# A change to a kernel

A Trainium2 kernel in Tile for eight cores. Each change is traced through the code before it is run; then its result is given, and at the end why.

## The inputs

From the reference program:

~~~python
D_MODEL = 1024
BATCH = 1
SEQ = 256
DEPTH = 1
DEC_BATCH = 1
DEC_SEQ = 2048
PAST_LEN = 512
GRID_W = 64
N_HEADS = 4
HEAD_DIM = 64
V_DIM = 2 * HEAD_DIM
ATTN_WIDTH = N_HEADS * V_DIM
QK_WIDTH = N_HEADS * 2 * HEAD_DIM
N_FOUR_GROUPS = 4
FOUR_GROUP = 128
FOUR_WIDTH = N_FOUR_GROUPS * FOUR_GROUP
PROJ_WIDTH = 2 * QK_WIDTH + ATTN_WIDTH + FOUR_WIDTH
MIX_WIDTH = ATTN_WIDTH + FOUR_WIDTH
D_FF = 4 * D_MODEL
ROPE_BASE = 10000.0
ROPE_AXIS_DIM = HEAD_DIM // 2
Q_BLOCK = 128
EPS = 1e-6
kernel_name = "hybrid_diffattn_fnet_prefix_dit_step"
_drawn_inputs = setup_float32
def setup_float32(seed: int = 0) -> dict:
    key = jax.random.key(0)
    ks = jax.random.split(key, 24)
    f32 = jnp.float32
    nrm = lambda k, shape, s: (jax.random.normal(k, shape, f32) * s)
    return {
        'x_prompt': nrm(ks[0], (BATCH, SEQ, D_MODEL), 1.0),
        'x_sample': nrm(ks[1], (DEC_BATCH, DEC_SEQ, D_MODEL), 1.0),
        'c': nrm(ks[2], (DEC_BATCH, D_MODEL), 1.0),
        'cache_k': nrm(ks[3], (DEC_BATCH, DEPTH, PAST_LEN, N_HEADS, 2, HEAD_DIM), 1.0),
        'cache_v': nrm(ks[4], (DEC_BATCH, DEPTH, PAST_LEN, N_HEADS, V_DIM), 1.0),
        'c_ctx': nrm(ks[5], (D_MODEL,), 1.0),
        'w_mod': nrm(ks[6], (DEPTH, D_MODEL, 6 * D_MODEL), 0.5 * D_MODEL ** -0.5),
        'b_mod': nrm(ks[7], (DEPTH, 6 * D_MODEL), 0.02),
        'norm1_g': 1.0 + nrm(ks[8], (DEPTH, D_MODEL), 0.02),
        'w_in': nrm(ks[9], (DEPTH, D_MODEL, PROJ_WIDTH), D_MODEL ** -0.5),
        'q_norm_g': 1.0 + nrm(ks[10], (DEPTH, HEAD_DIM), 0.02),
        'k_norm_g': 1.0 + nrm(ks[11], (DEPTH, HEAD_DIM), 0.02),
        'lambda_q1': nrm(ks[12], (DEPTH, HEAD_DIM), 0.1),
        'lambda_k1': nrm(ks[13], (DEPTH, HEAD_DIM), 0.1),
        'lambda_q2': nrm(ks[14], (DEPTH, HEAD_DIM), 0.1),
        'lambda_k2': nrm(ks[15], (DEPTH, HEAD_DIM), 0.1),
        'subln_g': 1.0 + nrm(ks[16], (DEPTH, V_DIM), 0.02),
        'w_four': nrm(ks[17], (DEPTH, N_FOUR_GROUPS, FOUR_GROUP, FOUR_GROUP), FOUR_GROUP ** -0.5),
        'w_out': nrm(ks[18], (DEPTH, MIX_WIDTH, D_MODEL), MIX_WIDTH ** -0.5),
        'norm2_g': 1.0 + nrm(ks[19], (DEPTH, D_MODEL), 0.02),
        'w1': nrm(ks[20], (DEPTH, D_MODEL, D_FF), D_MODEL ** -0.5),
        'w2': nrm(ks[21], (DEPTH, D_FF, D_MODEL), D_FF ** -0.5),
    }
def setup_float32(seed=0):
    import zlib
    import numpy as np
    out = dict(_drawn_inputs(seed))
    spreads = {}
    factors = {'cache_k': 4.783,
     'cache_v': 4.024,
     'norm1_g': 3.117,
     'q_norm_g': 8.0,
     'k_norm_g': 2.759,
     'lambda_q1': 8.0,
     'lambda_k1': 3.667,
     'lambda_q2': 64.0,
     'lambda_k2': 8.0,
     'subln_g': 23.943,
     'norm2_g': 6.17}
    for name, (base, spread) in spreads.items():
        noise = np.random.default_rng([zlib.crc32(name.encode()), seed]).standard_normal(out[name].shape)
        drawn = base * np.exp(spread * noise) if base else spread * noise
        out[name] = __import__('jax').numpy.asarray(drawn.astype(out[name].dtype))
    for name, factor in factors.items():
        out[name] = (out[name] * factor).astype(out[name].dtype)
    return out
def setup_inputs():
    return {k: jnp.asarray(v).astype(jnp.bfloat16) for k, v in setup_float32(0).items()}
~~~

## The kernel

This version passes the check below. Parts that the changes do not touch are left out, as marked.

~~~python
import math
import numpy as np
import ml_dtypes
from concourse import mybir
import concourse.bass as bass
from concourse.masks import make_identity
BF = mybir.dt.bfloat16
F32 = mybir.dt.float32
HF = mybir.dt.float16
ACTF = mybir.ActivationFunctionType
OP = mybir.AluOpType
AX = mybir.AxisListType
G8 = [list(range(8))]
EPS = 1e-6
LAM_INIT = 0.8 - 0.6 * math.exp(-0.3 * 0)
# ... lines 16 to 32 left out
        for par in range(2):
# ... lines 34 to 70 left out
def kernel(tc, ins, outs):
# ... lines 72 to 84 left out
    with contextlib.ExitStack() as st:
        P = st.enter_context(tc.sbuf_pool(name="cst", bufs=1))
        W = st.enter_context(tc.sbuf_pool(name="wk", bufs=2))
        PS = st.enter_context(tc.psum_pool(name="ps", bufs=2))
# ... lines 89 to 93 left out
        KB = 1024
        W4 = {"pT": (0, 3), "ac": (6144, 2), "oo": (10304, 2), "to": (12352, 2), "sqo": (13376, 2), "on": (14400, 2), "rl": (10400, 2)}
        def R4T(shape, dt, name):
            off, bufs = W4[name]
            return R4.tile(shape, dt, name=name, tag=name, offset=off, bufs=bufs)
        place = {
            "win": (R1, 0), "wm": (R1, 32 * KB), "xt": (R1, 44 * KB), "xp": (R1, 48 * KB), "xo": (R1, 52 * KB),
            "xpT": (R1, 54 * KB), "hT": (R1, 58 * KB), "hpT": (R1, 62 * KB), "snd_kq": (R1, 66 * KB),
            "snd_v": (R1, 72 * KB), "snd_f": (R1, 76 * KB),
            "wo": (R1, 64 * KB), "hid": (R1, 64 * KB), "rx_yp": (R1, 16 * KB), "ysp": (R1, 32 * KB),
            "dft": (R2, 0), "rx_kq": (R2, 16 * KB), "rx_v": (R2, 22 * KB), "rx_f": (R2, 26 * KB),
            "Ke0": (R2, 30 * KB), "Ke1": (R2, 35 * KB), "VE": (R2, 47 * KB),
            "Qe0": (R2, 42 * KB), "Qe1": (R2, 44 * KB), "feo": (R2, 52 * KB + 512), "eo0": (R2, 56 * KB + 512),
            "eo1": (R2, 58 * KB + 512), "rx_kv": (R2, 60 * KB + 512),
            "mixT": (R3, 9216), "bm": (R1, 80 * KB), "cr": (R1, 80 * KB + 1536), "vr": (R1, 80 * KB + 1792), "rope": (R2, 46 * KB), "snd_a": (R3, 13824), "rx_a": (R3, 13824 + 2048),
            "snd_c": (R3, 0), "rx_c": (R3, 2560), "x2T": (R3, 0),
        }
        place.update({"h2": (R4, 0), "sq2": (R4, 4640), "rb2": (R4, 9248)})
        for j_ in range(8):
            place[f"w1_{j_}"] = (R1, 8 * KB * j_)
            place[f"w2_{j_}"] = (R2, 8 * KB * j_)
        def T(shape, dt=BF, name=None):
            if name in place:
                pl, off = place[name]
                return pl.tile(shape, dt, name=name, tag=name, offset=off)
            return P.tile(shape, dt, name=name, tag=name)
        def tmp(shape, dt, name):
            off = {"sq": 0, "sqp": 40 * KB, "kn": 54 * KB, "t1": 56 * KB, "t2": 58 * KB, "qn": 54 * KB,
                   "sqh": 40 * KB, "lnh": 36 * KB, "rst": 32 * KB}[name]
            pl = R3 if name == "sq" else R1 if name in ("sqh", "lnh", "rst") else R2
            return pl.tile(shape, dt, name=name, tag=name, offset=off, bufs=1 if name == "sqp" else 2)
        PE_ = mybir.EngineType.PE
        ident = T([128, 128], BF, "ident")
        make_identity(nc, ident[:])
        ones = T([128, 128], BF, "ones")
        v.memset(ones[:], 1.0)
        epsT = T([128, 1], F32, "epsT")
        v.memset(epsT[:], EPS)
        ident16 = T([128, 128], HF, "ident16")
        v.tensor_copy(ident16[:], ident[:])
        def rsqrt(out_ap, in_ap, inv_n):
            ln = W.tile([128, 288], F32, name="ln", tag="ln")
            n = in_ap.free_size()
            s.activation(ln[:, 0:n], in_ap, ACTF.Ln, scale=inv_n, bias=epsT[:])
            s.activation(out_ap, ln[:, 0:n], ACTF.Exp, scale=-0.5)
        dma = nc.sync.dma_start
        dma2 = nc.scalar.dma_start
        xt = T([128, 2, 1024], BF, "xt")
        dma(out=xt[:], in_=ins["x_sample"][0].rearrange("(i r) d -> i r d", r=2))
        cr = T([16, 128], BF, "cr")
        dma2(out=cr[0:8, :], in_=ins["c"][0].rearrange("(k p) -> k p", p=128))
        dma2(out=cr[8:16, :], in_=ins["c_ctx"][:].rearrange("(k p) -> k p", p=128))
        bm = T([1, 768], BF, "bm")
        dma2(out=bm[:], in_=ins["b_mod"][:, :])
        wm = T([128, 8, 768], BF, "wm")
        wmd = ins["w_mod"][0].rearrange("(k p) n -> p k n", p=128)
        for j in range(2):
            dma(out=wm[:, 4 * j:4 * j + 4, :], in_=wmd[:, 4 * j:4 * j + 4, :])
        vr = T([19, 128], BF, "vr")
        dma2(out=vr[0:8, :], in_=ins["norm1_g"][0].rearrange("(k p) -> k p", p=128))
        dma2(out=vr[8:16, :], in_=ins["norm2_g"][0].rearrange("(k p) -> k p", p=128))
        dma2(out=vr[16:17, :], in_=ins["subln_g"][:, :])
        for j, nm in enumerate(("q_norm_g", "k_norm_g")):
            dma2(out=vr[17 + j:18 + j, :].rearrange("a (m d) -> a m d", m=2), in_=ins[nm][0:1, :].unsqueeze(1).to_broadcast([1, 2, 64]))
        win = T([128, 8, 2048], BF, "win")
        wind = ins["w_in"][0].rearrange("(k p) n -> p k n", p=128)
        def load_sec(sec):
            dma(out=win[:, :, sec * 512:(sec + 1) * 512], in_=wind[:, :, sec * 512:(sec + 1) * 512])
        load_sec(1)
        rope = T([128, 2, 256], HF, "rope")
# ... lines 164 to 170 stand in the diff
        Qe = [T([65, 1024], HF, f"Qe{m}") for m in range(2)]
        Ke = [T([65, 2560], HF, f"Ke{m}") for m in range(2)]
        Qpe = [T([65, 128], HF, f"Qpe{m}") for m in range(2)]
        Kpe = [T([65, 256], HF, f"Kpe{m}") for m in range(2)]
        for m in range(2):
            v.memset(Kpe[m][64:65, :], 1.0)
        mb = T([128, 2, 64], HF, "mb")
        v.memset(mb[:], 0.0)
        xT = T([128, 8, 288], BF, "xT")
        xpT = T([128, 8, 256], BF, "xpT")
        def transpose_rows(src, np_, dst, cp):
            pt = PS.tile([128, 1024], BF, name="tp", tag="tp", bufs=2)
            ptv_ = pt[:, 0:8 * np_].rearrange("p (k n) -> p k n", k=8)
            for k in range(8):
                t.transpose(ptv_[:, k, :], src[:, k * 128:(k + 1) * 128], ident[0:np_, 0:np_])
            cp(dst, ptv_)
        hT = T([128, 8, 256], HF, "hT")
        hpT = T([128, 8, 256], HF, "hpT")
        def norm_a(src):
            sq = tmp([128, 8, 288], BF, "sq")
# ... lines 191 to 197 stand in the diff
            rsqrt(rb[:, 0:256], pst[:, 0:256], 1.0 / 1024)
            hn = tmp([128, 8, 288], HF, "sq")
            v.tensor_tensor(hn[:, :, 0:256], src[:, :, 0:256], rb[:, 0:256].unsqueeze(1).to_broadcast([128, 8, 256]), op=OP.mult)
            return hn
        def norm_c(hn, dst, c):
# ... lines 203 to 209 stand in the diff
        ct = T([128, 16], F32, "ct")
        v.tensor_copy(ct[:], ptv[:, 0:16])
        ev = T([128, 16], F32, "ev")
        s.activation(ev[:], ct[:], ACTF.Exp, scale=-1.0)
        v.tensor_scalar(ev[:], ev[:], 1.0, None, op0=OP.add)
        v.reciprocal(ev[:], ev[:])
        sil = T([128, 8, 2], BF, "sil")
        v.tensor_tensor(sil[:].rearrange("p k c -> p c k"), ct[:].rearrange("p (c k) -> p c k", c=2),
                        ev[:].rearrange("p (c k) -> p c k", c=2), op=OP.mult)
        for j in range(2):
            transpose_rows(xt[:, j, :], 128, xT[:, :, j * 128:(j + 1) * 128], v.tensor_copy if j else s.copy)
        sqx = norm_a(xT)
        pm = PS.tile([128, 512], F32, name="mm", tag="mm", bufs=2)
# ... lines 223 to 226 left out
        for j in range(6):
            t.matmul(pm[:, 2 * j:2 * j + 2], lhsT=bm[0:1, j * 128:(j + 1) * 128], rhs=ones[0:1, 0:2],
# ... lines 229 to 231 left out
        hx = norm_b(xT, sqx)
        for m in range(2):
            v.memset(Ke[m][64:65, :], 1.0)
        ptv = PS.tile([128, 1024], BF, name="tp", tag="tp", bufs=2)
        t.transpose(ptv[:, 0:19], vr[:, :], ident[0:19, 0:19])
        vt = T([128, 19], F32, "vt")
# ... lines 238 to 242 left out
        xp = T([128, 2, 1024], BF, "xp")
        ck = T([128, 4, 128], BF, "ck")
        VE = T([128, 20, 130], BF, "VE")
# ... lines 246 to 254 left out
        dma(out=xp[:, 0, :], in_=xpd[bass.ds(half, 1), :, :].squeeze(0))
        dma(out=xp[:, 1, :], in_=xpd[bass.ds(1 - half, 1), :, :].squeeze(0))
        load_sec(2)
        load_sec(3)
        dma(out=ck[:], in_=ins["cache_k"][0, 0].rearrange("(t p) a m d -> p t (a m d)", p=128))
        dma(out=VE[:, 0:4, 0:128], in_=ins["cache_v"][0, 0].rearrange("(t p) a e -> p t (a e)", p=128))
# ... lines 261 to 264 left out
        gq = T([128, 2, 64], BF, "gq")
        dma(out=gq[:, 0, :], in_=ins["q_norm_g"][0:1, :].to_broadcast([128, 64]))
        dma(out=gq[:, 1, :], in_=ins["k_norm_g"][0:1, :].to_broadcast([128, 64]))
        lq = T([128, 4, 64], BF, "lq")
# ... lines 269 to 271 left out
        dma(out=dch[:], in_=dch_d[:, :].rearrange("p (a b) -> p a b", a=2))
        wf = T([128, 128], BF, "wf")
        dma(out=wf[:], in_=ins["w_four"][0, 0])
        dftp = T([128, 2, 256], BF, "dftp")
        dma(out=dftp[:], in_=dftp_d[bass.ds(half, 1), :, :].squeeze(0).rearrange("p (a b) -> p a b", a=2))
        dft = T([128, 2, 2, 4, 512], BF, "dft")
        dma(out=dft[:], in_=dft_d[bass.ds(half, 1), :, :].squeeze(0).rearrange("p (a b c d) -> p a b c d", a=2, b=2, c=4))
# ... lines 279 to 281 left out
        modv = mods[:].rearrange("p r (j c) -> p (r j) c", c=2)
        A1 = T([128, 8, 2], F32, "A1")
        A2 = T([128, 8, 2], F32, "A2")
        def scales(dst, o, go):
            v.tensor_scalar(dst[:], modv[:, o:o + 8, :], 1.0, None, op0=OP.add)
            v.tensor_tensor(dst[:], dst[:], vt[:, go:go + 8].unsqueeze(2).to_broadcast([128, 8, 2]), op=OP.mult)
        scales(A1, 8, 0)
        norm_c(hx, hT, 0)
        snd_kq = T([128, 8, 384], HF, "snd_kq")
        rx_kq = T([128, 8, 384], HF, "rx_kq")
        snd_v = T([128, 8, 256], BF, "snd_v")
        rx_v = T([128, 8, 256], BF, "rx_v")
        snd_f = T([128, 8, 256], BF, "snd_f")
        rx_f = T([128, 8, 256], BF, "rx_f")
        kqv = snd_kq[:].rearrange("p (h x) f -> p h x f", x=2)
# ... lines 297 to 299 left out
        def qk_a(sec, hp):
            if sec == 1:
                pk_ = PS.tile([128, 2, 512], F32, name="sTk", tag="sT", bufs=2)
                pk_ = pk_[:, 0, :]
            else:
                pk_ = PS.tile([128, 512], F32, name="mm", tag="mm", bufs=2)
                pk_ = pk_[:]
            qk_ps[sec, hp] = pk_
            for h in range(2):
                c0 = sec * 512 + (2 * hp + h) * 128
# ... lines 310 to 316 stand in the diff
            ssb = PS.tile([128, 512], F32, name="tpr", tag="tp", bufs=2)
            t.matmul(ssb[:], lhsT=bones[:], rhs=qk_st[sec, hp][:], start=True, stop=True)
            lnh = tmp([128, 512], F32, "lnh")
            s.activation(lnh[:], ssb[:], ACTF.Ln, scale=1.0 / 64, bias=epsT[:])
            rst = tmp([128, 512], F32, "rst")
            s.activation(rst[:], lnh[:], ACTF.Exp, scale=-0.5)
            kn = tmp([128, 512], HF, "kn")
            v.scalar_tensor_tensor(kn[:], qk_ps[sec, hp], gcol[:, sec:sec + 1], rst[:],
                                   op0=OP.mult, op1=OP.mult)
            t1 = tmp([128, 512], HF, "t1")
            v.tensor_tensor(h2v(t1[:]), h2v(kn[:]), rope[:, 0:1, :].to_broadcast([128, 2, 256]), op=OP.mult)
            qk_st[sec, hp] = (kn, t1)
        def qk_c(sec, hp):
            kn, t1 = qk_st[sec, hp]
            pr = PS.tile([128, 512], F32, name="tpr", tag="tp", bufs=2)
            t.matmul(pr[:], lhsT=rot[:], rhs=kn[:], start=True, stop=True)
            t2 = tmp([128, 512], HF, "t2")
            v.tensor_tensor(h2v(t2[:]), h2v(pr[:]), rope[:, 1:2, :].to_broadcast([128, 2, 256]), op=OP.mult)
# ... lines 335 to 354 stand in the diff
                cc.remote_dma_broadcast_einops(rb_, sb, remote_sem=r0, **kw)
                cc.wait_inc(r0, 16, acquire=[rb_])
        A2A = dict(rearrange="R p S f -> S p R f")
        AG = dict(repeat="R p f -> S p R f")
        gqf = T([128, 2, 64], F32, "gqf")
        gtab = T([128, 4, 64], F32, "gtab")
        qkp = T([128, 2, 256], HF, "qkp")
        VEp = T([128, 2, 130], BF, "VEp")
        fpr = T([128, 2, 128], BF, "fpr")
        KTp = T([128, 2, 128], HF, "KTp")
        QTp = T([128, 128], HF, "QTp")
        snd_kv = T([128, 256], BF, "snd_kv")
# ... lines 367 to 373 stand in the diff
            sq_ = tmp([128, 8, 64], F32, "sqp")
            pg_ = pp[:, 0:256].rearrange("p (h d) -> p h d", h=4)
            s.activation(sq_[:, 0:4, :], pg_, ACTF.Square)
            s.copy(VEp[:, j, 0:128], pp[:, 256:384])
            s.copy(fpr[:, j, :], pp[:, 384:512])
            ss = W.tile([128, 8], F32, name="ssh", tag="ssh")
            v.reduce_sum(ss[:, 0:4], sq_[:, 0:4, :], axis=AX.X)
            rs = W.tile([128, 8], F32, name="rsh", tag="rsh")
            rsqrt(rs[:, 0:4], ss[:, 0:4], 1.0 / 64)
            qn = tmp([128, 8, 64], HF, "qn")
            v.tensor_tensor(qn[:, 0:4, :], pg_, rs[:, 0:4].unsqueeze(2).to_broadcast([128, 4, 64]), op=OP.mult)
            v.tensor_tensor(qkp[:, j, :].rearrange("p (h d) -> p h d", h=4), qn[:, 0:4, :], gtab[:], op=OP.mult)
            if j == 0:
                v.tensor_copy(snd_kv[:, 0:128], qkp[:, 0, 128:256])
                v.tensor_copy(snd_kv[:, 128:256], VEp[:, 0, 0:128])
        def prompt_tr():
            pt = PS.tile([128, 1024], HF, name="tp", tag="tp", bufs=2)
            for j in range(2):
                t.transpose(pt[:, j * 128:(j + 1) * 128], qkp[:, j, 128:256], ident16[:])
# ... lines 393 to 398 left out
        KTc = T([128, 512], HF, "KTc")
# ... lines 400 to 402 left out
        rx_c = T([128, 8, 160], BF, "rx_c")
        nlam = T([128, 1], F32, "nlam")
        sub = T([128, 1], F32, "sub")
        def max_unit(qsel, ch, out):
            w = ch[0].free_size()
            sp = PS.tile([128, 2, 2, 256], F32, name="sT", tag="sT", bufs=2)
# ... lines 409 to 412 left out
        def put_max(mx, nqt, Q0, Q1):
            v.tensor_scalar(mb[:, 0:nqt, :].rearrange("p q (a b) -> p q a b", a=2)[:, :, :, 0], mx, -1.0, None, op0=OP.mult)
            tpm = PS.tile([128, 1024], HF, name="tp", tag="tp", bufs=2)
            for qt in range(nqt):
                t.transpose(tpm[0:64, qt * 128:(qt + 1) * 128], mb[:, qt, :], ident16[:])
            v.tensor_copy(Q0, tpm[0:1, 0:nqt * 128])
            v.tensor_copy(Q1, tpm[32:33, 0:nqt * 128])
        def scores(q, q0, nqt, K, k0):
            wq = nqt * 128
            sT = PS.tile([128, 2, 2, 256], F32, name="sT", tag="sT", bufs=2)
# ... lines 423 to 437 left out
        def finish(acc, nqt, dests, st_):
# ... lines 439 to 449 left out
            for qt in range(nqt):
                to = R4T([128, 128], F32, "to")
                v.tensor_scalar(to[:], ac[:, qt, 129:257], rz[:, qt, 1:2], None, op0=OP.mult)
                v.scalar_tensor_tensor(oo[:, qt, :], ac[:, qt, 0:128], rz[:, qt, 0:1], to[:], op0=OP.mult, op1=OP.add)
                sqo = R4T([128, 128], F32, "sqo")
                s.activation(sqo[:], oo[:, qt, :], ACTF.Square, accum_out=sso[:, qt:qt + 1])
            on = R4T([128, 2, 128], BF, "on")
            def mid():
              if st_ is not None:
                v.tensor_scalar(st_[:, :, 2], sso[:, 0:nqt], 3e38, None, op0=OP.is_le)
              rso = W.tile([128, 2], F32, name="rso", tag="rso")
              rsqrt(rso[:, 0:nqt], sso[:, 0:nqt], 1.0 / 128)
              for qt in range(nqt):
                v.tensor_scalar(on[:, qt, :], oo[:, qt, :], rso[:, qt:qt + 1], None, op0=OP.mult)
            def tail():
                po = PS.tile([128, 1024], BF, name="tp", tag="tp", bufs=2)
                for qt in range(nqt):
                    t.transpose(po[:, qt * 128:(qt + 1) * 128], on[:, qt, :], ident[:])
                for qt in range(nqt):
                    d, shp = dests[qt]
                    src = po[:, qt * 128:(qt + 1) * 128]
                    if shp:
                        src = src.rearrange("p (o i) -> p o i", o=shp)
                    v.tensor_scalar(d, src, sub[:], None, op0=OP.mult)
# ... lines 474 to 511 stand in the diff
        mxs = [T([128, 2, 2], F32, f"mxs{b}") for b in range(2)]
        mxf = T([128, 2, 2, 5], F32, "mxf")
        def qsel(b, qt):
            return [rx_kq[m * 64:(m + 1) * 64, 2 * b + qt, 256:384] for m in range(2)]
        def qrow(b):
# ... lines 517 to 544 stand in the diff
        feo = T([128, 2, 4, 2, 128], BF, "feo")
        eo = [T([128, 2, 2, 256], BF, f"eo{p}") for p in range(2)]
        pst_ = {}
        def f_ch():
            pg = PS.tile([128, 512], F32, name="tpr", tag="tp", bufs=2)
            for j in range(2):
                t.matmul(pg[:, j * 128:(j + 1) * 128], lhsT=dch[:, j, :], rhs=wf[:], start=True, stop=True)
            for j in range(4):
                v.tensor_scalar(gm[:, j, :], pg[:, (j // 2) * 128:(j // 2 + 1) * 128], 1.0 if j % 2 == 0 else -1.0, None, op0=OP.mult)
        def f_p1():
            pf = PS.tile([128, 512], F32, name="tpr", tag="tp", bufs=2)
# ... lines 556 to 558 left out
        def f_p2():
            pf2 = PS.tile([128, 512], F32, name="tpr", tag="tp", bufs=2)
# ... lines 561 to 563 left out
        def f_eo():
            rfv = rx_f[:].rearrange("p r (a e) -> p r a e", a=2)
            v.tensor_tensor(feo[:, 0], rfv[:, 0:4], rfv[:, 4:8], op=OP.add)
            v.tensor_tensor(feo[:, 1], rfv[:, 0:4], rfv[:, 4:8], op=OP.subtract)
            v.tensor_copy(gt[:], feo[0:1, 1, 0, 0, 0:1])
        def f_n(p, e):
            pe = PS.tile([128, 512], F32, name="tpr", tag="tp", bufs=2)
            for c in range(4):
                t.matmul(pe[:], lhsT=feo[:, p, c, e, :], rhs=dft[:, p, e, c, :], start=(c == 0), stop=(c == 3))
            v.tensor_copy(eo[p][:, e].rearrange("p a b -> p (a b)"), pe[:])
        def f_mix(p):
            py = PS.tile([128, 512], F32, name="tpr", tag="tp", bufs=2)
            for lh in range(2):
                oc, os_ = (0, 3) if lh == 0 else (1, 2)
                o = py[:, lh * 256:(lh + 1) * 256]
                t.matmul(o, lhsT=gm[:, 0, :], rhs=eo[p][:, 0, 0, :], start=True, stop=False)
                t.matmul(o, lhsT=gm[:, 3, :], rhs=eo[p][:, 0, 1, :], start=False, stop=False)
                t.matmul(o, lhsT=gm[:, oc, :], rhs=eo[p][:, 1, 0, :], start=False, stop=False)
                t.matmul(o, lhsT=gm[:, os_, :], rhs=eo[p][:, 1, 1, :], start=False, stop=True)
            v.tensor_copy(snd_c[:, :, p * 64:(p + 1) * 64], py[:].rearrange("p (r i) -> p r i", r=8))
        def p_s():
            max_unit([QTp[m * 64:(m + 1) * 64, :] for m in range(2)],
                     [KTp[m * 64:(m + 1) * 64].rearrange("p a b -> p (a b)") for m in range(2)], mxp[:, 0, :])
        def p_put():
            put_max(mxp[:], 1, Qpe[0][64:65, :], Qpe[1][64:65, :])
        def p_sc():
            pst_["p"] = scores([q[:] for q in Qpe], 0, 1, [k[:] for k in Kpe], 0)
        def p_av():
            acc = [PS.tile([128, 512], F32, name="tpr", tag="tp", bufs=2)]
            weigh(acc, pst_["p"], 1, VEp, 0, 2)
            pst_["m"], pst_["t"] = finish(acc, 1, [(snd_c[:, :, 128:144], 8)], None)
        def p_t():
            transpose_rows(xo[:, :], 32, xT[:, :, 256:288], v.tensor_copy)
            pst_["t"]()
        def p_m():
            pst_["m"]()
        def c_send():
            send(snd_c[:], rx_c[:], "c", A2A)
        def attend(full, st_, fill):
            steps = [(b, k0) for b in range(4) for k0 in range(0, 20, 2)]
            todo = {}
            def units(b, at):
                for qt in range(2):
# ... lines 607 to 610 left out
                    else:
                        todo.setdefault(at + 2 * qt, []).append(
                            lambda qt=qt: max_unit(qsel(b, qt), chunks[0], mxs[b % 2][:, qt, :]))
                if full:
                    todo.setdefault(at + 3, []).append(lambda: v.reduce_max(mxs[b % 2][:], mxf[:], axis=AX.X))
                todo.setdefault(at + 5, []).append(lambda: put_max(mxs[b % 2][:], 2, *qrow(b)))
# ... lines 617 to 623 left out
            for at, f in fill:
                todo.setdefault(at, []).append(f)
            acc, prev = None, None
            def back(b, k0, pT, at):
                nonlocal acc
                if k0 == 0:
                    acc = [PS.tile([128, 512], F32, name="mm", tag="mm", bufs=2) for _ in range(2)]
                weigh(acc, pT, 2, VE, k0, 20)
                if k0 == 18:
                    md, tl = finish(acc, 2, [(snd_a[:, 2 * b + qt, :], 0) for qt in range(2)],
                                st_[:, 2 * b:2 * b + 2, :] if st_ is not None else None)
                    if b < 3:
                        todo.setdefault(at + 2, []).append(md)
# ... lines 637 to 642 stand in the diff
                for f in todo.get(at, []):
                    f()
                if prev is not None:
                    back(*prev, at)
# ... lines 647 to 665 stand in the diff
        for hd in range(4):
            dma(out=ko[:, hd], in_=rxk[:, hd, :, 0:128])
            dma(out=vo[:, hd], in_=rxk[:, hd, :, 128:256])
        W2 = [T([128, 4, 1024], BF, f"w2_{j}") for j in range(2)]
        def load_w2(j):
# ... lines 671 to 735 stand in the diff
            pp = PS.tile([128, 512], F32, name="mlp", tag="mm" if f % 2 else "tp", bufs=2)
            for k in range(8):
                t.matmul(pp[:, 0:290], lhsT=W1[f // 4][:, k, (f % 4) * 128:(f % 4 + 1) * 128], rhs=h2[:, k, :],
                         start=(k == 0), stop=(k == 7))
            return pp
        def w1_ev(f, pp):
            bi = W.tile([128, 2], F32, name="bi", tag="bi")
            v.tensor_copy(bi[:], pp[:, 288:290])
            rl = R4T([128, 288], F32, "rl")
            v.tensor_tensor(rl[:], pp[:, 0:288], rb2[:], op=OP.mult)
# ... lines 746 to 759 stand in the diff
        def w2_mm(dm, a0, a1, tag):
            pp = PS.tile([128, 512], F32, name="mlp", tag=tag, bufs=2)
            for k in range(32):
                t.matmul(pp[:, 0:a1 - a0], lhsT=W2[k // 4][:, k % 4, dm * 128:(dm + 1) * 128], rhs=hid[:, k, a0:a1],
                         start=(k == 0), stop=(k == 31))
            return pp
        def w2_ev(pp, dm, a0, a1, ys_dst):
            yT = W.tile([128, 288], BF, name="yT", tag="yT")
            for (b0, b1, c) in ((a0, min(a1, 256), 0), (256, a1, 1)):
                if b0 < b1:
                    v.scalar_tensor_tensor(yT[:, b0:b1], pp[:, b0 - a0:b1 - a0], modv[:, 40 + dm, c:c + 1], x2T[:, dm, b0:b1],
                                           op0=OP.mult, op1=OP.add)
            po = PS.tile([128, 1024], BF, name="sTy", tag="sT", bufs=2)
            n = 0
            for b0 in range(a0, min(a1, 256), 128):
                t.transpose(po[:, n * 128:(n + 1) * 128], yT[:, b0:b0 + 128], ident[:])
                n += 1
            if a1 > 256:
                t.transpose(po[0:32, 256:384], yT[:, 256:288], ident[:])
# ... lines 779 to 787 stand in the diff
        def flush():
            while queue:
                queue.pop(0)()
        for q in range(3):
            ys = W.tile([128, 2, 256], BF, name="ys", tag="ys")
            for d2 in range(2):
                pp = w2_mm(2 * q + d2, 0, 288, "mm" if d2 else "tp")
                flush()
                later(lambda pp=pp, dm=2 * q + d2, dst=ys[:, :, d2 * 128:(d2 + 1) * 128]: w2_ev(pp, dm, 0, 288, dst))
            def out_q(q=q, ys=ys):
                ry = R1.tile([128, 8, 512], BF, name=f"ry{q}", tag=f"ry{q}", offset=8 * KB * q if q < 2 else 40 * KB)
                send(ys[:].rearrange("p a n -> p (a n)"), ry[:], f"y{q}", AG)
                ryv = ry[:].rearrange("p r (a n) -> p r a n", a=2)
                for a in range(2):
                    dma(out=o1[:, :, a, q * 256:(q + 1) * 256], in_=ryv[:, :, a, :])
            later(out_q)
        for a, (a0, a1) in ((1, (128, 288)), (0, (0, 128))):
            yl = W.tile([128, 256], BF, name="yl", tag="yl")
            for d2 in range(2):
                pp = w2_mm(6 + d2, a0, a1, "mm" if d2 else "tp")
                flush()
                later(lambda pp=pp, dm=6 + d2, a0=a0, a1=a1, dst=yl[:, d2 * 128:(d2 + 1) * 128].unsqueeze(1): w2_ev(pp, dm, a0, a1, dst))
# ... lines 810 to 822 left out
~~~

## The check

Each version is built for the chip and then run in the instruction-level simulator with its race detector on. The run must end, and the outputs must be finite and agree with the reference within bounds. A version can fail by a data race, a semaphore race, a deadlock, NaN or inf, wrong values, a read of memory that it has not written, or a refusal by the build. The simulator fills memory that was never written with NaN and refuses most reads of bytes that still belong to an earlier tile. Tile gives a tile its slot at its first write; tiles of one tag take their slots in the order in which the code first writes them, while other ready work may be reordered; a deadlock over slots is found when the kernel is built.

## Change 1, to the kernel above

~~~diff
--- before.py
+++ after.py
@@ -164,7 +164,7 @@
         dma(out=rope[:], in_=rope_d[bass.ds(pid, 1), :, :].squeeze(0).rearrange("p (a b) -> p a b", a=2))
         rot = T([128, 128], HF, "rot")
         dma(out=rot[:], in_=rot_d[:, :])
-        bones = T([128, 128], F32, "bones")
+        bones = T([128, 128], BF, "bones")
         v.memset(bones[:], 0.0)
         for m in range(2):
             v.memset(bones[m * 64:(m + 1) * 64, m * 64:(m + 1) * 64], 1.0)
@@ -191,7 +191,7 @@
             v.tensor_tensor(sq[:, :, 0:256], src[:, :, 0:256], src[:, :, 0:256], op=OP.mult)
             return sq
         def norm_b(src, sq):
-            pst = PS.tile([128, 512], F32, name="mm", tag="mm", bufs=2)
+            pst = PS.tile([128, 512], F32, name="tpr", tag="tp", bufs=2)
             for k in range(8):
                 t.matmul(pst[:, 0:256], lhsT=ones[:], rhs=sq[:, k, 0:256], start=(k == 0), stop=(k == 7))
             rb = W.tile([128, 288], BF, name="rb", tag="rb")
@@ -203,7 +203,8 @@
             for k in range(8):
                 v.tensor_scalar(dst[:, k, :], hn[:, k, 0:256], A1[:, k, c:c + 1], modv[:, k, c:c + 1],
                                 op0=OP.mult, op1=OP.add)
-        ms = tc.manual_schedule(engines={PE_})
+        ALL_ = {PE_, mybir.EngineType.DVE, mybir.EngineType.Activation, mybir.EngineType.Pool}
+        ms = tc.manual_schedule(engines=ALL_)
         ms.__enter__()
         ptv = PS.tile([128, 1024], BF, name="tp", tag="tp", bufs=2)
         t.transpose(ptv[:, 0:16], cr[:, :], ident[0:16, 0:16])
@@ -310,7 +311,7 @@
                 for k in range(8):
                     t.matmul(pk_[:, h * 256:(h + 1) * 256], lhsT=win[:, k, c0:c0 + 128], rhs=hT[:, k, :],
                              start=(k == 0), stop=(k == 7))
-            sqh = tmp([128, 512], F32, "sqh")
+            sqh = tmp([128, 512], BF, "sqh")
             s.activation(sqh[:], pk_, ACTF.Square)
             qk_st[sec, hp] = sqh
         def qk_b(sec, hp):
@@ -335,20 +336,24 @@
             if sec == 1:
                 ko_ = kqv[:, 2 * hp:2 * hp + 2, 0, 0:256]
                 v.tensor_tensor(ko_, h2v(t1[:]), h2v(t2[:]), op=OP.add)
-                v.tensor_copy(kqv[:, 2 * hp:2 * hp + 2, 1, 0:256], ko_)
+                g.tensor_copy(kqv[:, 2 * hp:2 * hp + 2, 1, 0:256], ko_)
             else:
                 v.tensor_tensor(kqv[:, 2 * hp:2 * hp + 2, :, 256:384],
                                 t1[:].rearrange("p (h x n) -> p h x n", h=2, x=2),
                                 t2[:].rearrange("p (h x n) -> p h x n", h=2, x=2), op=OP.add)
         def vf(sec, dst, par):
-            pp = PS.tile([128, 2, 512], F32, name="sTv", tag="sT", bufs=2)
-            pp = pp[:, 0, :]
+            if sec == 2:
+                pp = PS.tile([128, 2, 512], F32, name="sTv", tag="sT", bufs=2)
+                pp = pp[:, 0, :]
+            else:
+                pp = PS.tile([128, 512], F32, name="mm", tag="mm", bufs=2)
+                pp = pp[:]
             for k in range(8):
                 t.matmul(pp, lhsT=hT[:, k, par * 128:(par + 1) * 128],
                          rhs=win[:, k, sec * 512:(sec + 1) * 512], start=(k == 0), stop=(k == 7))
             dv = dst[:].rearrange("p (h x) f -> p h x f", x=2)
             s.copy(dv[:, :, 0, par * 128:(par + 1) * 128], pp.rearrange("p (h n) -> p h n", h=4))
-            v.tensor_copy(dv[:, :, 1, par * 128:(par + 1) * 128], dv[:, :, 0, par * 128:(par + 1) * 128])
+            g.tensor_copy(dv[:, :, 1, par * 128:(par + 1) * 128], dv[:, :, 0, par * 128:(par + 1) * 128])
         def send(sb, rb_, stream, kw):
             with tc.collective(stream=stream, replica_groups=G8, shared_outs=[rb_], sems=1) as cc:
                 (r0,) = cc.sems
@@ -367,7 +372,7 @@
         rx_kv = T([128, 8, 256], BF, "rx_kv")
         winv = win[:].rearrange("p k (s n) -> p k s n", s=4)
         def prompt_proj(j):
-            pp = PS.tile([128, 512], F32, name="mm", tag="mm", bufs=2)
+            pp = PS.tile([128, 512], F32, name="tpr", tag="tp", bufs=2)
             for k in range(8):
                 t.matmul(pp[:], lhsT=hpT[:, k, j * 128:(j + 1) * 128],
                          rhs=winv[:, k, :, bass.ds(head * 128, 128)], start=(k == 0), stop=(k == 7))
@@ -474,38 +479,30 @@
             return mid, tail
         qk_a(1, 0)
         qk_a(1, 1)
+        qk_b(1, 0)
         qk_a(0, 0)
-        qk_b(1, 0)
-        qk_a(0, 1)
         qk_b(1, 1)
         qk_c(1, 0)
+        qk_a(0, 1)
         qk_b(0, 0)
         qk_c(1, 1)
+        vf(2, snd_v, 0)
         qk_b(0, 1)
         qk_c(0, 0)
-        vf(2, snd_v, 0)
+        vf(2, snd_v, 1)
         qk_c(0, 1)
         send(snd_kq[:], rx_kq[:], "kq", A2A)
-        vf(2, snd_v, 1)
         send(snd_v[:], rx_v[:], "v", A2A)
-        for j in range(2):
-            transpose_rows(xp[:, j, :], 128, xpT[:, :, j * 128:(j + 1) * 128], s.copy)
         pt = PS.tile([128, 1024], BF, name="tp", tag="tp", bufs=2)
         for j in range(4):
             t.transpose(pt[:, j * 128:(j + 1) * 128], ck[:, j, :], ident[:])
         v.tensor_copy(KTc[:], pt[:, 0:512])
         for m in range(2):
             v.tensor_copy(Ke[m][0:64, 0:512], KTc[m * 64:(m + 1) * 64, :])
+        v.memset(VE[:, :, 128:129], 1.0)
+        v.memset(VEp[:, :, 128:129], 1.0)
         vf(3, snd_f, 0)
-        vf(3, snd_f, 1)
-        send(snd_f[:], rx_f[:], "f", A2A)
         gt = T([1, 1], BF, "gt")
-        hp_ = norm_b(xpT, norm_a(xpT))
-        norm_c(hp_, hpT, 1)
-        v.tensor_scalar(gqf[:, 0, :], gq[:, 0, :], 0.125, None, op0=OP.mult)
-        v.tensor_copy(gqf[:, 1, :], gq[:, 1, :])
-        for w in range(4):
-            v.tensor_copy(gtab[:, w, :], gqf[:, w // 2, :])
         chunks = [[KTc[m * 64:(m + 1) * 64, :] for m in range(2)]]
         for j in range(4):
             chunks.append([rx_kq[m * 64:(m + 1) * 64, 2 * j:2 * j + 2, 0:256] for m in range(2)])
@@ -517,28 +514,40 @@
             return [Qe[m][64:65, b * 256:(b + 1) * 256] for m in range(2)]
         for qt in range(2):
             max_unit(qsel(0, qt), chunks[0], mxs[0][:, qt, :])
-        prompt_proj(0)
-        put0 = lambda: put_max(mxs[0][:], 2, *qrow(0))
         for m in range(2):
             v.tensor_copy(Qe[m][0:64, :].rearrange("p (r n) -> p r n", r=8), rx_kq[m * 64:(m + 1) * 64, :, 256:384])
-            v.tensor_copy(Ke[m][0:64, 512:1536].rearrange("p (r n) -> p r n", r=4), rx_kq[m * 64:(m + 1) * 64, 0:4, 0:256])
-        prompt_proj(1)
-        put0()
-        for m in range(2):
-            v.tensor_copy(Ke[m][0:64, 1536:2560].rearrange("p (r n) -> p r n", r=4), rx_kq[m * 64:(m + 1) * 64, 4:8, 0:256])
-        v.memset(VE[:, :, 128:129], 1.0)
-        v.tensor_copy(VE[:, 4:20, 0:128], rx_v[:].rearrange("p r (a e) -> p (r a) e", a=2))
-        v.memset(VEp[:, :, 128:129], 1.0)
-        send(snd_kv[:], rx_kv[:], "kv", AG)
+        vf(3, snd_f, 1)
+        put_max(mxs[0][:], 2, *qrow(0))
+        send(snd_f[:], rx_f[:], "f", A2A)
+        for j in range(2):
+            for m in range(2):
+                v.tensor_copy(Ke[m][0:64, 512 + 1024 * j:1536 + 1024 * j].rearrange("p (r n) -> p r n", r=4),
+                              rx_kq[m * 64:(m + 1) * 64, 4 * j:4 * j + 4, 0:256])
+            if j == 0:
+                v.tensor_copy(VE[:, 4:20, 0:128], rx_v[:].rearrange("p r (a e) -> p (r a) e", a=2))
         lp = T([128, 2, 64], F32, "lp")
-        for j in range(2):
-            v.tensor_tensor(lp[:, j, :], lq[:, 2 * j, :], lq[:, 2 * j + 1, :], op=OP.mult)
         ls = T([128, 2], F32, "ls")
-        v.reduce_sum(ls[:], lp[:], axis=AX.X)
-        s.activation(ls[:], ls[:], ACTF.Exp)
-        v.tensor_tensor(nlam[:], ls[:, 1:2], ls[:, 0:1], op=OP.subtract)
-        v.tensor_scalar(nlam[:], nlam[:], -LAM_INIT, None, op0=OP.add)
-        v.tensor_scalar(sub[:], vt[:, 16:17], 1.0 - LAM_INIT, None, op0=OP.mult)
+        def consts():
+            v.tensor_scalar(gqf[:, 0, :], gq[:, 0, :], 0.125, None, op0=OP.mult)
+            v.tensor_copy(gqf[:, 1, :], gq[:, 1, :])
+            for w in range(4):
+                v.tensor_copy(gtab[:, w, :], gqf[:, w // 2, :])
+            for j in range(2):
+                v.tensor_tensor(lp[:, j, :], lq[:, 2 * j, :], lq[:, 2 * j + 1, :], op=OP.mult)
+            v.reduce_sum(ls[:], lp[:], axis=AX.X)
+            s.activation(ls[:], ls[:], ACTF.Exp)
+            v.tensor_tensor(nlam[:], ls[:, 1:2], ls[:, 0:1], op=OP.subtract)
+            v.tensor_scalar(nlam[:], nlam[:], -LAM_INIT, None, op0=OP.add)
+            v.tensor_scalar(sub[:], vt[:, 16:17], 1.0 - LAM_INIT, None, op0=OP.mult)
+        hold = {}
+        def xp_tr(j):
+            transpose_rows(xp[:, j, :], 128, xpT[:, :, j * 128:(j + 1) * 128], v.tensor_copy if j else s.copy)
+        def xp_a():
+            hold["sq"] = norm_a(xpT)
+        def xp_b():
+            hold["h"] = norm_b(xpT, hold["sq"])
+        def xp_c():
+            norm_c(hold["h"], hpT, 1)
         gm = T([128, 4, 128], BF, "gm")
         uvp = T([128, 256], BF, "uvp")
         mxp = T([128, 1, 2], F32, "mxp")
@@ -637,6 +646,8 @@
                         todo.setdefault(at + 4, []).append(tl)
                     else:
                         md()
+                        if st_ is not None:
+                            flag()
                         tl()
             for at, (b, k0) in enumerate(steps):
                 pT = scores([q[:] for q in Qe], b * 256, 2, [k[:] for k in Ke], k0)
@@ -647,19 +658,55 @@
                 prev = (b, k0, pT)
             back(*prev, 40)
         stat = T([128, 8, 3], F32, "stat")
-        attend(False, stat, [(0, prompt_tr), (1, f_eo), (1, f_ch), (2, p_s), (3, f_p1), (4, lambda: f_n(0, 0)),
-                             (5, p_put), (6, lambda: f_n(0, 1)), (7, p_sc), (8, f_p2), (9, lambda: f_mix(0)), (11, p_av),
-                             (12, p_m), (13, lambda: f_n(1, 0)), (14, p_t), (15, lambda: f_n(1, 1)), (18, lambda: f_mix(1)), (18, c_send)])
+        oki = T([1, 1], mybir.dt.int32, "oki")
+        def flag():
+            okr = T([128, 1], F32, "okr")
+            v.tensor_reduce(okr[:], stat[:], axis=AX.XY, op=OP.min)
+            okb = T([128, 1], BF, "okb")
+            v.tensor_copy(okb[:], okr[:])
+            pk = PS.tile([128, 512], F32, name="mm", tag="mm", bufs=2)
+            t.matmul(pk[0:1, 0:1], lhsT=okb[:], rhs=ones[:, 0:1], start=True, stop=True)
+            v.tensor_copy(oki[:], pk[0:1, 0:1])
+        def kv_send():
+            send(snd_kv[:], rx_kv[:], "kv", AG)
+        wo = T([128, 8, 1024], BF, "wo")
+        W1 = [T([128, 8, 512], BF, f"w1_{j}") for j in range(8)]
+        def load_late():
+            for k0 in (4, 0):
+                g.tensor_copy(wo[0:1, k0, 0:1], gt[:])
+                dma(out=wo[:, k0:k0 + 4, :], in_=ins["w_out"][0].rearrange("(k p) n -> p k n", p=128)[:, k0:k0 + 4, :])
+            for j in range(8):
+                g.tensor_copy(W1[j][0:1, 0, 0:1], gt[:])
+                dma(out=W1[j][:], in_=ins["w1"][0].rearrange("(k p) n -> p k n", p=128)[:, :, j * 512:(j + 1) * 512])
+        mixT = T([128, 8, 288], BF, "mixT")
+        x2T = T([128, 8, 288], F32, "x2T")
+        COLS = ((0, 256, 0), (256, 288, 1))
+        def mix_f():
+            scales(A2, 32, 8)
+            rcv = rx_c[:].rearrange("p (h x) f -> p h x f", x=2)
+            for par in range(2):
+                v.tensor_copy(mixT[:, 4:8, par * 128:(par + 1) * 128].rearrange("p h (x i) -> p h x i", x=2),
+                              rcv[:, :, :, par * 64:(par + 1) * 64])
+            for j in range(2):
+                v.tensor_copy(mixT[:, 4 * j:4 * j + 4, 256:288].rearrange("p h (x i) -> p h x i", x=2),
+                              rcv[:, :, :, 128 + 16 * j:144 + 16 * j])
+        def wo_half(dm, pw, k0, base):
+            for k in range(k0, k0 + 4):
+                t.matmul(pw, lhsT=wo[:, k, dm * 128:(dm + 1) * 128], rhs=mixT[:, k, :], start=(k == k0), stop=(k == k0 + 3))
+            for (a0, a1, c) in COLS:
+                v.scalar_tensor_tensor(x2T[:, dm, a0:a1], pw[:, a0:a1], modv[:, 16 + dm, c:c + 1], base[:, dm, a0:a1],
+                                       op0=OP.mult, op1=OP.add)
+        def wo_f(dm):
+            pw = PS.tile([128, 512], F32, name="tpr", tag="tp", bufs=2)
+            wo_half(dm, pw[:, 0:288], 4, xT)
+        fill = [(0, lambda: xp_tr(0)), (1, lambda: xp_tr(1)), (2, xp_a), (3, consts), (4, xp_b), (5, xp_c), (5, f_ch), (6, f_eo),
+                (8, lambda: prompt_proj(0)), (9, lambda: prompt_proj(1)), (10, kv_send), (10, load_late), (10, lambda: f_n(0, 0)),
+                (11, prompt_tr), (12, lambda: f_n(0, 1)), (13, p_s), (14, f_p1), (15, p_put), (16, lambda: f_mix(0)),
+                (17, p_sc), (18, p_av), (18, f_p2), (19, p_m), (19, lambda: f_n(1, 0)), (20, p_t), (21, lambda: f_n(1, 1)),
+                (23, lambda: f_mix(1)), (23, c_send), (28, mix_f)]
+        fill += [(29 + dm, lambda dm=dm: wo_f(dm)) for dm in range(8)]
+        attend(False, stat, fill)
         ms.__exit__(None, None, None)
-        wo = T([128, 8, 1024], BF, "wo")
-        gate = gt[:]
-        for k0 in range(0, 8, 4):
-            v.tensor_copy(wo[0:1, k0, 0:1], gate)
-            dma(out=wo[:, k0:k0 + 4, :], in_=ins["w_out"][0].rearrange("(k p) n -> p k n", p=128)[:, k0:k0 + 4, :])
-        W1 = [T([128, 8, 512], BF, f"w1_{j}") for j in range(8)]
-        for j in range(8):
-            v.tensor_copy(W1[j][0:1, 0, 0:1], gate)
-            dma(out=W1[j][:], in_=ins["w1"][0].rearrange("(k p) n -> p k n", p=128)[:, :, j * 512:(j + 1) * 512])
         ko = outs[2].rearrange("a b (x i) h m d -> i (a b h) x (m d)", x=2)
         vo = outs[3].rearrange("a b (x i) h e -> i (a b h) x e", x=2)
         rxk = rx_kv[:].rearrange("p (h x) f -> p h x f", x=2)
@@ -671,65 +718,36 @@
             dma(out=W2[j][:], in_=ins["w2"][0].rearrange("(k p) n -> p k n", p=128)[:, 4 * j:4 * j + 4, :])
         for j in range(2):
             load_w2(j)
-        scales(A2, 32, 8)
-        mixT = T([128, 8, 288], BF, "mixT")
-        rcv = rx_c[:].rearrange("p (h x) f -> p h x f", x=2)
-        for par in range(2):
-            v.tensor_copy(mixT[:, 4:8, par * 128:(par + 1) * 128].rearrange("p h (x i) -> p h x i", x=2),
-                          rcv[:, :, :, par * 64:(par + 1) * 64])
-        for j in range(2):
-            v.tensor_copy(mixT[:, 4 * j:4 * j + 4, 256:288].rearrange("p h (x i) -> p h x i", x=2),
-                          rcv[:, :, :, 128 + 16 * j:144 + 16 * j])
-        x2T = T([128, 8, 288], F32, "x2T")
-        COLS = ((0, 256, 0), (256, 288, 1))
-        def banks():
-            po_ = []
-            for j in range(2):
-                q_ = PS.tile([128, 2, 512], F32, name="sTo", tag="sT", bufs=2)
-                po_ += [q_[:, 0, 0:288], q_[:, 1, 0:288]]
-            for tg in ("tp", "tp", "mm", "mm"):
-                q_ = PS.tile([128, 512], F32, name="po", tag=tg, bufs=2)
-                po_.append(q_[:, 0:288])
-            return po_
-        po_ = banks()
-        for dm in range(8):
-            for k in range(4, 8):
-                t.matmul(po_[dm], lhsT=wo[:, k, dm * 128:(dm + 1) * 128], rhs=mixT[:, k, :], start=(k == 4), stop=(k == 7))
-            for (a0, a1, c) in COLS:
-                v.scalar_tensor_tensor(x2T[:, dm, a0:a1], po_[dm][:, a0:a1], modv[:, 16 + dm, c:c + 1], xT[:, dm, a0:a1],
-                                       op0=OP.mult, op1=OP.add)
-        okr = T([128, 1], F32, "okr")
-        v.tensor_reduce(okr[:], stat[:], axis=AX.XY, op=OP.min)
-        okb = T([128, 1], BF, "okb")
-        v.tensor_copy(okb[:], okr[:])
-        pk = PS.tile([128, 512], F32, name="mm", tag="mm", bufs=2)
-        t.matmul(pk[0:1, 0:1], lhsT=okb[:], rhs=ones[:, 0:1], start=True, stop=True)
-        oki = T([1, 1], mybir.dt.int32, "oki")
-        v.tensor_copy(oki[:], pk[0:1, 0:1])
         nok = nc.values_load(oki[0:1, 0:1], min_val=0, max_val=128)
         with tc.If(nok < 128):
             attend(True, None, [])
         send(snd_a[:], rx_a[:], "a", A2A)
-        ms = tc.manual_schedule(engines={PE_})
+        ms = tc.manual_schedule(engines=ALL_)
         ms.__enter__()
         h2 = T([128, 8, 290], BF, "h2")
+        sq2 = T([128, 8, 288], BF, "sq2")
         v.tensor_copy(h2[:, :, 288:290], modv[:, 24:32, :])
-        sq2 = T([128, 8, 288], BF, "sq2")
         v.tensor_copy(mixT[:, 0:4, 0:256], rx_a[:].rearrange("p (h x) i -> p h (x i)", x=2))
         W2 += [T([128, 4, 1024], BF, f"w2_{j}") for j in range(2, 8)]
         for j in range(2, 8):
-            v.tensor_copy(W2[j][0:1, 0, 0:1], mixT[0:1, 0, 0:1])
+            g.tensor_copy(W2[j][0:1, 0, 0:1], mixT[0:1, 0, 0:1])
             load_w2(j)
-        po_ = banks()
+        po_ = []
+        for j in range(2):
+            q_ = PS.tile([128, 2, 512], F32, name="sTo", tag="sT", bufs=2)
+            po_ += [q_[:, 0, 0:288], q_[:, 1, 0:288]]
+        for tg in ("tp", "tp", "mm", "mm"):
+            q_ = PS.tile([128, 512], F32, name="po", tag=tg, bufs=2)
+            po_.append(q_[:, 0:288])
         for dm in range(8):
-            for k in range(4):
-                t.matmul(po_[dm], lhsT=wo[:, k, dm * 128:(dm + 1) * 128], rhs=mixT[:, k, :], start=(k == 0), stop=(k == 3))
-            for (a0, a1, c) in COLS:
-                v.scalar_tensor_tensor(x2T[:, dm, a0:a1], po_[dm][:, a0:a1], modv[:, 16 + dm, c:c + 1], x2T[:, dm, a0:a1],
-                                       op0=OP.mult, op1=OP.add)
+            wo_half(dm, po_[dm], 0, x2T)
             s.activation(h2[:, dm, 0:256], x2T[:, dm, 0:256], ACTF.Copy, scale=A2[:, dm, 0:1])
-            g.tensor_scalar(h2[:, dm, 256:288], x2T[:, dm, 256:288], A2[:, dm, 1:2], None, op0=OP.mult)
-            s.activation(sq2[:, dm, :], x2T[:, dm, :], ACTF.Square)
+            v.tensor_scalar(h2[:, dm, 256:288], x2T[:, dm, 256:288], A2[:, dm, 1:2], None, op0=OP.mult)
+        for dm in range(8):
+            if dm < 3:
+                g.tensor_tensor(sq2[:, dm, :], x2T[:, dm, :], x2T[:, dm, :], op=OP.mult)
+            else:
+                s.activation(sq2[:, dm, :], x2T[:, dm, :], ACTF.Square)
         hid = T([128, 32, 288], BF, "hid")
         rb2 = T([128, 288], F32, "rb2")
         def w1_mm(f):
@@ -746,14 +764,15 @@
             for (a0, a1, c) in ((0, 256, 0), (256, 288, 1)):
                 v.tensor_scalar(rl[:, a0:a1], rl[:, a0:a1], bi[:, c:c + 1], 0.0, op0=OP.add, op1=OP.max)
             s.activation(hid[:, f, :], rl[:], ACTF.Square)
-        first = [w1_mm(0)]
+        first = [w1_mm(f) for f in range(4)]
         pst = PS.tile([128, 512], F32, name="rs2", tag="sT", bufs=2)
         for k in range(8):
             t.matmul(pst[:, 0:288], lhsT=ones[:], rhs=sq2[:, k, :], start=(k == 0), stop=(k == 7))
         rsqrt(rb2[:], pst[:, 0:288], 1.0 / 1024)
-        w1_ev(0, first[0])
-        for f in range(1, 32):
-            w1_ev(f, w1_mm(f))
+        for f in range(32):
+            w1_ev(f, first[f] if f < 4 else pp)
+            if 3 <= f < 31:
+                pp = w1_mm(f + 1)
         ysp = T([32, 1024], BF, "ysp")
         rx_yp = T([32, 8, 1024], BF, "rx_yp")
         o1 = outs[1][0].rearrange("(r i a) d -> i r a d", r=8, a=2)
@@ -779,9 +798,6 @@
             v.tensor_copy(ys_dst, po[:, 0:n * 128].rearrange("p (a n) -> p a n", a=n))
             if a1 > 256:
                 s.copy(ysp[:, dm * 128:(dm + 1) * 128], po[0:32, 256:384])
-        ms.__exit__(None, None, None)
-        ms = tc.manual_schedule(engines={PE_, mybir.EngineType.Pool})
-        ms.__enter__()
         queue = []
         def later(fn):
             queue.append(fn)
~~~

### Trace

1. The hunks in diff order.
   - `bones` and `sqh` go from F32 to BF.
   - The `norm_b` statistic moves from tag "mm" to "tp".
   - The first manual schedule covers PE, DVE, Activation and Pool instead of PE alone.
   - The duplicating copies in `qk_c` and `vf` move to `g`; `vf(3, ...)` takes "mm".
   - `prompt_proj` accumulates in "tp".
   - The main sequence is reordered; the xp transposes, `norm_a/b/c` of the prompt and both `prompt_proj` calls leave it and become fill items of `attend`.
   - `flag` runs inside `attend` after b = 3.
   - `kv_send`, `load_late`, `mix_f` and `wo_f` become fill items.
   - The banks of the second output pass, the engines of `h2`/`sq2`, and the W1 prefetch (four ahead) change.
   - The schedule switch before the w2 phase goes.

2. `bones`/`sqh`. `t.matmul(ssb[:], lhsT=bones[:], rhs=qk_st[sec, hp][:])` now has two BF operands and an F32 PSUM output. The values 0 and 1 of `bones` are exact in BF, and rounding a square costs about 2^-9 relative before a sum of 64 terms. Legal, and numerically small.

3. Pool copies. Does any `g` operand lie in PSUM? `g.tensor_copy(kqv[...,1,...], ko_)` reads `snd_kq`; the `vf` one reads `dv`, a view of `snd_v` or `snd_f`. All are SBUF tiles, so the Trainium skill's PSUM page, which bars GpSimd from PSUM, is not violated. `g.tensor_tensor(sq2, x2T, x2T)` is SBUF too.

4. W1 prefetch. `first` takes f = 0..3 with tags tp, mm, tp, mm, which is two per tag with two slots. The loop: f = 0, 1, 2 evacuate only; f = 3 evacuates `first[3]`, then issues `w1_mm(4)` on tp, freed by `w1_ev(0)`; f = 4 evacuates that and issues 5; a middle trip, f = 17, evacuates 17 and issues 18; f = 30 issues 31; f = 31 evacuates it. Counts and slots agree.

5. `load_late` at step 10. `wo` covers R1 64 to 80 KB, over `hpT` (62 to 66 KB), whose last reader is `prompt_proj(1)` at step 9, and over the send buffers. `W1[6]` covers R1 48 to 56 KB, over `xo` at 52 KB, which `p_t` reads at step 20. Does Pool stall there? Its `g.tensor_copy(W1[6][0:1, 0, 0:1], gt[:])` must await that PE transpose. The printed fills between 10 and 20 put no other Pool compute on which PE depends; `c_send` comes at 23. So this is a long stall, not by itself a cycle. The instructions inside the collectives are not fully shown.

6. `gt` is written by `f_eo` (fill 6), before `load_late` (10) reads it. `consts` at 3 writes `gtab` before `prompt_proj` at 8. `xp_a`, `xp_b`, `xp_c` at 2, 4, 5 precede `hpT`'s reader at 8. Every moved read has an earlier writer under the same name.

7. R3 overlays. `sq` at R3 0 has two buffers of 8*288*2 = 4608 bytes, ending at 9216. `xp_a`'s square and the normalised tile are finished with by `xp_c` at 5; `snd_c` at R3 0 is first written at 16 by `f_mix(0)`. `x2T` (9216 bytes at R3 0) is first written at 29, after `mix_f` at 28 reads `rx_c`. This order is consistent.

8. R2 overlays, since `prompt_proj` moved. It uses `sq_ = tmp([128, 8, 64], F32, "sqp")` at R2 40 KB, 2048 bytes, ending where `Qe0` begins at 42 KB and starting where `Ke1` (35 KB + 5120) ends. That one is free.

9. The other temporary there is `qn = tmp([128, 8, 64], HF, "qn")`: offset 54 KB = 55296, two buffers of 1024 bytes, ending at 57344. `tmp` sends it to R2, because its name is neither "sq" nor in the R1 tuple. `feo` is `T([128, 2, 4, 2, 128], BF, "feo")` at R2 52*1024+512 = 53760, 2*4*2*128*2 = 4096 bytes, ending at 57856. Both `qn` slots lie wholly inside `feo`. Which comes first?

10. The old code ran `prompt_proj(0)` and `prompt_proj(1)` before `attend`, and `f_eo` at fill 1, so `qn` was dead before `feo` began. The new list has `(6, f_eo)`, then `(8, lambda: prompt_proj(0))`, `(9, lambda: prompt_proj(1))`. So `v.tensor_tensor(feo[:, 0], ...)` gives `feo` its bytes at step 6, and `v.tensor_tensor(qn[:, 0:4, :], pg_, ...)` asks for part of the same bytes at step 8. The latter must await the release of `feo`, which follows its last reader.

11. The readers of `feo` are the matmuls `lhsT=feo[:, p, c, e, :]` in `f_n`, at fills 10, 12, 19 and 21. The last is `f_n(1, 1)` at 21. Can PE reach it while DVE stands at step 8's `qn` write? DVE is now in `ALL_`, so its order is the code's order, and everything DVE does after step 8 is behind that write.

12. PE's path to step 21: `f_n(0, 0)` takes a "tp" tile, freed only by `v.tensor_copy(eo[p][:, e]...)`, a DVE instruction behind the stalled one. The tag has two slots, and `prompt_proj(0)`'s own `pp` holds one until that `qn` write reads `pg_`. `prompt_proj(1)` takes another, and `f_n(0, 0)` at 10 is left without a slot. Independently, `f_n(1, *)` is ordered on PE after `f_mix(0)` at 16, whose `rhs=eo[p]...` needs DVE's copies. PE therefore cannot reach step 21, `feo` is never released, and DVE never moves: a closed cycle.

13. Could the scheduler lift the `qn` write ahead of `f_eo`? With DVE fixed to code order it cannot, and the slot is in any case claimed in order of first write. Could `feo` be released part by part? A tile's release depends on all its accessors, and `feo[:, 1]` is read at 19 and 21.

14. Remaining places, briefly. `flag` takes an "mm" tile after `md()`; the lines with which `finish` evacuates `acc` are partly left out, so no claim rests on them. `oki` is written before `nc.values_load`. In the `h2` and `sq2` layout of R4, 0 + 4640 and 4640 + 4608 = 9248 meet `rb2` exactly.

15. Weighing: the W1 stall of step 5 is survivable on the printed lines; the `qn`/`feo` overlap closes a cycle through DVE and PE on every schedule that respects the manual order. It is a wait over slots, which is found when the kernel is built, before any value could go wrong. The forecast is a deadlock between `prompt_proj(0)`'s `qn` write and `f_n(1, 1)`.

Verdict before the run: it deadlocks (chance of passing: 4 in 100).

### Result

The version deadlocked.

~~~text
concourse.bass_interp.DeadlockException: Deadlock detected!
Tile w2_0_1765 (needed by I-1767, InstDMACopy from kernel.py::718) is waiting for a slot of tag 'w2_0' (without tag= or offset=, a tile's tag is its name) of pool 'r2' (bufs=1); live tiles on the bytes of that tag's free slots: dft_359.
Tile w2_1_1766 (needed by I-1768, InstDMACopy from kernel.py::718) is waiting for a slot of tag 'w2_1' (without tag= or offset=, a tile's tag is its name) of pool 'r2' (bufs=1); live tiles on the bytes of that tag's free slots: dft_359.
Tile qn_873 (needed by I-874, InstTensorTensor from kernel.py::389) is waiting for a slot of tag 'qn' (without tag= or offset=, a tile's tag is its name) of pool 'r2' (bufs=2); live tiles on the bytes of that tag's free slots: feo_635.
Tile tpr_955 (needed by I-956, InstMatmult from kernel.py::581) is waiting for a slot of tag 'tp' of pool 'ps' (bufs=2); all of that tag's slots are held by tpr_854, tpr_893.
If the tiles on a line above must be live at the same time, raise bufs= for their tag or give some of them another tag.
If tiles on the same bytes must be live at the same time, give one of them other bytes, for example with offset= or a larger ring window.
Core 0, ins I-875, InstTensorTensor from kernel.py::390 deadlocked waiting for instruction I-874, InstTensorTensor from kernel.py::389 to complete in instruction I-875
Core 0, ins I-876, InstTensorCopy from kernel.py::392 deadlocked waiting for instruction I-875, InstTensorTensor from kernel.py::390 to complete in instruction I-876
Core 0, ins I-877, InstTensorCopy from kernel.py::393 deadlocked waiting for instruction I-876, InstTensorCopy from kernel.py::392 to start in instruction I-877
Core 0, ins I-907, InstTensorReduce from kernel.py::385 deadlocked waiting for instruction I-877, InstTensorCopy from kernel.py::393 to start in instruction I-907
[cut]
~~~

## Trying a fix

Steps 9 to 12 found it. qn_873, asked for by I-874 at line 389, is the `qn` write of `prompt_proj(0)`; feo_635 holds its bytes, while tpr_854 and tpr_893 block tpr_955. `feo` must first be written after `prompt_proj(1)`, before `load_late` reads `gt`.

~~~diff
--- before.py
+++ after.py
@@ -700,6 +700,6 @@
             pw = PS.tile([128, 512], F32, name="tpr", tag="tp", bufs=2)
             wo_half(dm, pw[:, 0:288], 4, xT)
-        fill = [(0, lambda: xp_tr(0)), (1, lambda: xp_tr(1)), (2, xp_a), (3, consts), (4, xp_b), (5, xp_c), (5, f_ch), (6, f_eo),
-                (8, lambda: prompt_proj(0)), (9, lambda: prompt_proj(1)), (10, kv_send), (10, load_late), (10, lambda: f_n(0, 0)),
+        fill = [(0, lambda: xp_tr(0)), (1, lambda: xp_tr(1)), (2, xp_a), (3, consts), (4, xp_b), (5, xp_c), (5, f_ch),
+                (8, lambda: prompt_proj(0)), (9, lambda: prompt_proj(1)), (9, f_eo), (10, kv_send), (10, load_late), (10, lambda: f_n(0, 0)),
                 (11, prompt_tr), (12, lambda: f_n(0, 1)), (13, p_s), (14, f_p1), (15, p_put), (16, lambda: f_mix(0)),
                 (17, p_sc), (18, p_av), (18, f_p2), (19, p_m), (19, lambda: f_n(1, 0)), (20, p_t), (21, lambda: f_n(1, 1)),
~~~

With `f_eo` after `prompt_proj(1)`, both `qn` tiles have had their last read on DVE before `feo` claims 53760 to 57856, and `gt` and `feo` are still written before `load_late` and `f_n(0, 0)`. No size or slot count changes. The remaining risk is Pool's wait for `xo`, from fill 10 to fill 20: it closes a cycle only if a left-out line needs Pool in between. A pass is likelier than not. Chance of passing: 76 in 100.

The patched version passed the check.

The pass confirms that writing `feo` after `prompt_proj(1)` removes the closed wait and that Pool's wait for `xo` starts no deadlock; the patched version was not run on a chip. It cures the fault by program order. It gives up the place of `f_eo` at fill 6, three fills earlier and further ahead of `f_n(0, 0)`. The try's "must first be written after" is too strong: bytes for both `qn` slots that no live tile holds would also break this wait.

## Why change 1 failed

Rule, from the code and the message: a tile whose bytes overlap a live tile waits for its release, and a release waits for every accessor. An engine held in code order cannot pass that wait. Before the change both `prompt_proj` calls stood before `attend`, so `qn` was dead before `feo`. The build stops while the instructions are being ordered, so no program exists and nothing reaches a chip.

The trace in hindsight. The forecast was right, and by the real cause. Steps 9 and 10 decided it; steps 11 and 12 closed the cycle.

Step 11 is false in "The readers of `feo` are the matmuls": `v.tensor_copy(gt[:], feo[0:1, 1, 0, 0, 0:1])` in `f_eo` reads it too, at fill 6. The last reader is still `f_n(1, 1)`. Step 1 is false in saying that the banks of the second output pass change: the diff only writes `banks()` out in place, with the same two "sT", two "tp" and two "mm" tiles; it is the first pass, now `wo_f`, that moves to "tp". Nothing rested on either.

The Pool stall of step 5 also stands in the patched version, where `load_late` is still at fill 10 and `p_t` at 20, so that pass settles it as no deadlock. Step 14's doubt over `finish`, left open because of left-out lines, caused no failure in the patched version, which keeps `flag`.

To carry over. When work moves under a schedule that fixes an engine's order, recompute the byte ranges of its temporaries placed by offset and compare them with every tile first written before the new place and last read or written after it.
